# A change to a kernel

A Trainium2 kernel in raw Bass for eight cores. Each change is traced through the code before it is run; then its result is given, and at the end why.

## The inputs

From the reference program:

~~~python
D_MODEL = 1024
BATCH = 8
SEQ = 4096
DEPTH = 1
CHUNK = 64
Q_BLOCK = 128
N_MEM = 256
HEAD_DIM = 64
A_HEADS = 4
A_QK_DIM = HEAD_DIM
A_V_DIM = 2 * HEAD_DIM
B_HEADS = 8
B_DIM = HEAD_DIM
B_LEFT_CHUNKS = 8
B_BAND = B_LEFT_CHUNKS + 1
REL_CLIP = 128
C_HEADS = 4
C_DIM = 128
D_FF = 2816
ROPE_THETA = 10000.0
EPS = 1e-6
NEG = -1e30
N_BRANCH = 3
A_Q = A_HEADS * 2 * A_QK_DIM
A_V = A_HEADS * A_V_DIM
B_W = B_HEADS * B_DIM
C_W = C_HEADS * C_DIM
BRANCH_W = 512
IN_COLS = 2 * A_Q + A_V + 3 * B_W + C_W
def setup_inputs(seed: int = 0) -> dict:
    key = jax.random.key(seed)
    ks = iter(jax.random.split(key, 40))
    L, D, F = DEPTH, D_MODEL, D_FF
    def w(shape, fan_in):
        return jax.random.normal(next(ks), shape, jnp.float32) * (fan_in ** -0.5)
    def gain(shape):
        return 1.0 + 0.01 * jax.random.normal(next(ks), shape, jnp.float32)
    def small(shape, s):
        return s * jax.random.normal(next(ks), shape, jnp.float32)
    return {
        "x": jax.random.normal(next(ks), (BATCH, SEQ, D), jnp.float32),
        "mem": jax.random.normal(next(ks), (BATCH, N_MEM, D), jnp.float32),
        "ffn1_norm": gain((L, D)),
        "ffn1_wg": w((L, D, F), D),
        "ffn1_wu": w((L, D, F), D),
        "ffn1_wd": w((L, F, D), F),
        "mix_norm": gain((L, D)),
        "w_in": w((L, D, IN_COLS), D),
        "a_q_norm": gain((L, A_QK_DIM)),
        "a_k_norm": gain((L, A_QK_DIM)),
        "a_lambda": small((L, 4, A_QK_DIM), 0.1),
        "a_sub_norm": gain((L, A_V_DIM)),
        "b_q_norm": gain((L, B_DIM)),
        "b_k_norm": gain((L, B_DIM)),
        "b_rel_bias": small((L, B_HEADS, 2 * REL_CLIP + 1), 0.1),
        "mem_norm": gain((L, D)),
        "w_mem_kv": w((L, D, 2 * C_W), D),
        "c_q_norm": gain((L, C_DIM)),
        "c_k_norm": gain((L, C_DIM)),
        "w_gate": w((L, D, N_BRANCH * D), D),
        "b_gate": small((L, N_BRANCH * D), 0.01),
        "w_branch": w((L, N_BRANCH, BRANCH_W, D), BRANCH_W),
        "w_out": w((L, D, D), D),
        "ffn2_norm": gain((L, D)),
        "ffn2_wg": w((L, D, F), D),
        "ffn2_wu": w((L, D, F), D),
        "ffn2_wd": w((L, F, D), F),
        "final_norm": gain((L, D)),
    }
~~~

## The kernel

This version passes the check below. Parts that the changes do not touch are left out, as marked.

~~~python
import math
from contextlib import ExitStack
import numpy as np
import concourse.bass as bass
import concourse.mybir as mybir
from concourse.bass_utils import run_bass_kernel_spmd
F32 = mybir.dt.float32
BF16 = mybir.dt.bfloat16
AF = mybir.ActivationFunctionType
ALU = mybir.AluOpType
AX = mybir.AxisListType.X
D = 1024
SEQ = 4096
NMEM = 256
DFF = 2816
NFC = DFF // 128
T = 512
EPS = 1e-6
NSLOT = 4
SLOTW = 4096
LA = 6
LAMBDA_INIT = 0.8 - 0.6 * math.exp(-0.3 * 0)
PV_FFN1, PV_MIX, PV_FFN2, PV_FIN, PV_MEMN = 0, 8, 16, 24, 32
# ... lines 24 to 30 left out
CM_INV1024, CM_BD64, CM_C128, CM_ONES, CM_IDENT, CM_ROT, CM_MASKA, CM_ONESL, CM_ONESR, CM_SEL0, CM_SEL1 = range(11)
NCM = 11
NEG = -30000.0
SM_NEGLAM, SM_GSUB, SM_EPS, SM_ONE = 0, 1, 2, 8
CSCALE = 128.0 ** -0.5
# ... lines 36 to 60 left out
    for nm, w in units:
# ... lines 62 to 64 left out
UNITS, UOFF, WALLW = build_units()
# ... lines 66 to 97 left out
    wall = np.empty((128, WALLW), np.float32)
    for nm, w in UNITS:
# ... lines 100 to 128 left out
    cm = np.zeros((128, NCM, 128), np.float32)
# ... lines 130 to 149 left out
    pos = np.arange(S, dtype=np.float32)
# ... lines 151 to 159 left out
    bt = rel[:, idx]
    return np.ascontiguousarray(bt.transpose(1, 0, 2)).astype(np.float32)
class Dry:
    def then_inc(self, sem, value=1):
        return self
    def wait_ge(self, sem, value):
        return self
    def matmul(self, *a, **k):
        return self
    def activation(self, *a, **k):
        return self
    def copy(self, *a, **k):
        return self
    def mul(self, *a, **k):
        return self
    def tensor_tensor(self, *a, **k):
        return self
    def scalar_tensor_tensor(self, *a, **k):
        return self
# ... lines 179 to 188 left out
    def dma_start(self, *a, **k):
        return self
# ... lines 191 to 194 left out
    def wait_ge(self, name, sem, value):
        if value > self.seen.get(name, 0):
            self.seen[name] = value
            self.e.wait_ge(sem, value)
# ... lines 199 to 214 left out
    def sig(self, name, *key):
        n = self.count[name] = self.count.get(name, 0) + 1
        assert self.dry or self.value[(name, *key)] == n
        self.value[(name, *key)] = n
        return self._sem(name), 1
    def dsig(self, name, *key):
        n = self.count[name] = self.count.get(name, 0) + 16
        assert self.dry or self.value[(name, *key)] == n
        self.value[(name, *key)] = n
        return self._sem(name), 16
    def at(self, name, *key):
        return name, self._sem(name), (self.value.get((name, *key), 1) if self.dry else self.value[(name, *key)])
    def vacant(self, key, bank):
        b, n = self.need[bank]
        self.bank[key] = (bank, self.tenants[bank])
        self.tenants[bank] += 1
        self.need[bank] = (bank, self.tenants[bank])
        return f"free{b}", self._sem(f"free{b}"), n
# ... lines 233 to 237 left out
    def filled(self, key):
        return self.sig(f"full{self.bank[key][0]}", key)
    def full(self, key):
        return self.at(f"full{self.bank[key][0]}", key)
    def release(self, key):
        return self._sem(f"free{self.bank[key][0]}"), 1
    def released(self, key):
        b, n = self.bank.get(key, (0, 0))
        return f"free{b}", self._sem(f"free{b}"), n + 1
# ... lines 247 to 253 left out
    def take(self):
        b = self.banks[self.n % len(self.banks)]
        self.n += 1
        return b
JOBS = [(nm, i) for nm in ("ak", "av", "aq", "bk", "bv", "bq", "cq") for i in range(4)]
ROPED = ("ak", "aq")
TOKEN_MAJOR = ("av", "bv")
FM = [i for i, (nm, _) in enumerate(JOBS) if nm not in TOKEN_MAJOR]
RP = [i for i, (nm, _) in enumerate(JOBS) if nm in ROPED]
JOB = {j: i for i, j in enumerate(JOBS)}
JOB_CM = {"ak": CM_BD64, "aq": CM_BD64, "bk": CM_BD64, "bq": CM_BD64, "cq": CM_C128}
JOB_PV = {"ak": PV_AK, "aq": PV_AQ, "bk": PV_BK, "bq": PV_BQ, "cq": PV_CQ}
def build_program(S=SEQ, debug=False):
    NT = S // T
# ... lines 268 to 270 left out
    memT = nc.dram_tensor("memT", [D, NMEM], F32, kind="ExternalInput").ap()
    wall = nc.dram_tensor("wall", [128, WALLW], F32, kind="ExternalInput").ap()
    pvec_d = nc.dram_tensor("pvec", [128, NPV], F32, kind="ExternalInput").ap()
    cmat_d = nc.dram_tensor("cmat", [128, NCM * 128], F32, kind="ExternalInput").ap()
    cos_d = nc.dram_tensor("cosT", [128, S], F32, kind="ExternalInput").ap()
    sin_d = nc.dram_tensor("sinT", [128, S], F32, kind="ExternalInput").ap()
    btab_d = nc.dram_tensor("btab", [128, 8, 640], F32, kind="ExternalInput").ap()
    outT = nc.dram_tensor("outT", [D, S], F32, kind="ExternalOutput").ap()
    scr = nc.dram_tensor("scr", [128, WALLW], BF16, kind="Internal").ap()
# ... lines 280 to 286 left out
    x_sb = sb("x_sb", [128, 8, T], F32)
    hT = sb("hT", [128, 8, T], BF16)
    U = sb("U", [128, 24, T], BF16)
    wring = sb("wring", [128, NSLOT, SLOTW], BF16)
    cos_sb = sb("cos_sb", [128, T], F32)
    sin_sb = sb("sin_sb", [128, T], F32)
    BT = sb("BT", [128, 8, 640], BF16)
    mkT = sb("mkT", [128, 4, NMEM], BF16)
    mvc = sb("mvc", [128, 2, 4, AVW], BF16)
    cm = sb("cm", [128, NCM, 128], BF16)
# ... lines 297 to 301 left out
    ftmp = sb("ftmp", [128, 6, T], F32)
    etmp = sb("etmp", [128, 6, T], BF16)
    qn = sb("qn", [128, 2, T], BF16)
    psall = es.enter_context(nc.psum_tensor("psall", [128, 8, 512], F32))
    ps = [psall[:, i, :] for i in range(8)]
    def hid(fc):
        return U[:, fc, :]
    def C(i, m=128):
        return cm[:, i, 0:m]
# ... lines 311 to 321 left out
    ERING, BLAG = 7, 3
# ... lines 323 to 328 left out
    def a_weighted(t):
        nkb = 4 * t + 4
        plan, done = [], 0
# ... lines 332 to 343 left out
        plan[-1] += range(done, 4 * nkb)
        return plan
    Uf = U[:, 8:24, :].bitcast(F32).rearrange("p (k a) c -> p k (a c)", a=2)
    xflat = x_sb[:, :, :].rearrange("p a b -> p (a b)")
# ... lines 348 to 358 left out
    def gain(col):
        return pv[:, col:col + 1]
# ... lines 361 to 364 left out
    def job_dst(t, nm, i):
        if nm == "ak":
            return akT[:, i, t * T:(t + 1) * T]
        if nm == "aq":
            return aqT(i)
        if nm == "bk":
            return bkT[:, i, (t % 2) * T:(t % 2) * T + T]
        if nm == "bq":
            return bqT(i)
        if nm == "cq":
            return cqT(i)
        if nm == "av":
            return avc[:, t * 4 + i, :, 0:128]
        return bvc[:, (t * 4 + i) % 8, :, 0:64]
    per_tile = [f"ffn1_up{i}" for i in range(11)] + [f"ffn1_dn{dc}" for dc in range(8)]
    per_tile += ["in_ak", "in_av", "in_aq", "in_bk", "in_bv", "in_bq", "in_cq"]
    for dc in range(8):
        per_tile.append(f"gate{dc}")
        if dc % 2 == 0:
# ... lines 384 to 393 stand in the diff
    NORM_GAIN = (PV_FFN1, PV_MIX, PV_FFN2, PV_FIN)
    def b_blocks(t):
        return list(range(max(0, 4 * t - 4), 4 * t + 4))
    def b_cols(t, j):
# ... lines 398 to 400 left out
        return [(cc, j) for cc in range(4) for j in b_blocks(t)]
    def bank_of(key):
        return ps[V.bank[key][0]]
    def tick(tails):
# ... lines 405 to 418 stand in the diff
        def stat_mm(t, n, kc, square, bank=7):
            key = ("st", t, n)
            if kc == 0:
                q.wait_ge(*vacant(key, bank))
            mm = e.matmul(ps[bank][:, :], C(CM_INV1024), square, start=(kc == 0), stop=(kc == 7), skip_group_check=True)
            if kc == 7:
# ... lines 425 to 446 stand in the diff
                q.wait_ge(*vacant(key, b := nb.take()))
                q.wait_ge(*at("mksq", h))
                e.matmul(ps[b][:, 0:NMEM], C(CM_C128), sqh[:, h % 2, 0:NMEM], start=True, stop=True).then_inc(*filled(key))
            unit_end[i] = ("mk", 3)
            i = unit("mv")
            for mb in range(2):
# ... lines 453 to 459 stand in the diff
        def ffn(t, f):
            nb = Rotation(range(7))
            n_in, n_out = (0, 1) if f == 1 else (2, 3)
            for fc in range(NFC):
                if fc % 2 == 0:
                    i = unit(f"ffn{f}_up{fc // 2}")
                for part in range(2):
                    key = ("gu"[part], t, f, fc)
                    q.wait_ge(*vacant(key, b := nb.take()))
                    for kc in range(8):
                        q.wait_ge(*at("h", t, n_in, kc))
                        mm = e.matmul(ps[b][:, :], Wv(i, ((2 * (fc % 2) + part) * 8 + kc) * 128, 128), hT[:, kc, :],
                                      start=(kc == 0), stop=(kc == 7))
                    mm.then_inc(*filled(key))
                unit_end[i] = key
                if f == 1 and fc == 0 and t > 0:
                    q.wait_ge(*at("xsq", t - 1, 3, 7))
                    stat_mm(t - 1, 3, 7, U[:, 23, :])
            nb.over(range(6))
            for dc in range(8):
                i = unit(f"ffn{f}_dn{dc}")
                key = ("dn", t, f, dc)
                q.wait_ge(*vacant(key, b := nb.take()))
                for fc in range(NFC):
                    q.wait_ge(*released(("u", t, f, fc)))
                    mm = e.matmul(ps[b][:, :], Wv(i, fc * 128, 128), hid(fc), start=(fc == 0), stop=(fc == NFC - 1))
                mm.then_inc(*filled(key))
                unit_end[i] = key
                if dc >= 1:
                    q.wait_ge(*at("xsq", t, n_out, dc - 1))
                    stat_mm(t, n_out, dc - 1, U[:, 22 + (dc - 1) % 2, :])
                if f == 2 and t + 1 < NT and dc in (0, 2):
# ... lines 492 to 494 left out
            if f == 1 or t + 1 == NT:
                q.wait_ge(*at("xsq", t, n_out, 7))
                stat_mm(t, n_out, 7, U[:, 23, :])
# ... lines 498 to 503 stand in the diff
                    if ci == 0:
                        slot[nm] = unit(f"in_{nm}")
                    i = slot[nm]
                    key = ("pj", t, step)
                    q.wait_ge(*vacant(key, b := nb.take()))
                    for kc in range(8):
                        q.wait_ge(*at("h", t, 1, kc))
                        if nm in TOKEN_MAJOR:
                            mm = e.matmul(ps[b][:, :], hT[:, kc, ci * 128:(ci + 1) * 128], Wv(i, kc * 512, 512),
                                          start=(kc == 0), stop=(kc == 7))
                        else:
                            mm = e.matmul(ps[b][:, :], Wv(i, (ci * 8 + kc) * 128, 128), hT[:, kc, :],
                                          start=(kc == 0), stop=(kc == 7))
                    mm.then_inc(*filled(key))
                    unit_end[i] = key
                if step - 1 in FM:
                    key = ("hs", t, step - 1)
                    q.wait_ge(*vacant(key, b := nb.take()))
                    q.wait_ge(*at("hsq", t, step - 1))
                    e.matmul(ps[b][:, :], C(JOB_CM[JOBS[step - 1][0]]), sqh[:, FM.index(step - 1) % 2, :],
                             start=True, stop=True).then_inc(*filled(key))
                if step - 2 in RP:
                    key = ("rt", t, step - 2)
                    q.wait_ge(*vacant(key, b := nb.take()))
                    q.wait_ge(*released(("pj", t, step - 2)))
                    e.matmul(ps[b][:, :], C(CM_ROT), qn[:, RP.index(step - 2) % 2, :],
                             start=True, stop=True).then_inc(*filled(key))
        def a_tail(t, h, nb):
# ... lines 532 to 534 left out
            q.wait_ge(*vacant(key, b := nb.take()))
            q.wait_ge(*at("onorm", t, h))
            for qb in range(4):
                mm = e.matmul(ps[b][:, qb * 128:qb * 128 + 128], onorm[:, qb, :], C(CM_IDENT), start=(qb == 0),
                              stop=(qb == 3), skip_group_check=True)
            mm.then_inc(*filled(key))
            yield
        def attention_a(t, tails, nb):
# ... lines 543 to 545 left out
            def weighted(n):
# ... lines 547 to 554 left out
                for comp in range(2):
                    E = a_exp(n, comp)
                    q.wait_ge(*released(("aS", t, h, j, comp)))
                    for qb in range(qb0, 4):
                        g = 4 * comp + qb
                        mm = e.matmul(ps[g // 3][:, (g % 3) * 129:(g % 3) * 129 + 129], E[:, qb * 128:qb * 128 + 128],
# ... lines 561 to 564 left out
            for n, (h, j) in enumerate(order):
# ... lines 566 to 573 left out
                for comp in range(2):
                    rows = slice(comp * 64, comp * 64 + 64)
                    mm = e.matmul(ps[bs[comp]][:, c0:T], akT[rows, h, j * 128:(j + 1) * 128], aqT(h)[rows, c0:T],
                                  start=True, stop=not diag, skip_group_check=True)
                    if diag:
                        mm = e.matmul(ps[bs[comp]][:, c0:c0 + 128], C(CM_IDENT), C(CM_MASKA), start=False,
# ... lines 580 to 602 left out
        def attention_b(t, tails):
# ... lines 604 to 622 left out
            for n, (cc, j) in enumerate(order):
# ... lines 624 to 629 left out
                for half in range(2):
                    rows = slice(half * 64, half * 64 + 64)
                    mm = e.matmul(ps[b + half][:, 0:c1 - c0], bkT[rows, cc, (j % 8) * 128:(j % 8 + 1) * 128],
# ... lines 633 to 647 left out
        def attention_c(t, tails):
            nb = Rotation((4, 5, 6, 7))
            q.wait_ge(*at("mones"))
            q.wait_ge(*released(("mv", 1)))
            for step in range(6):
# ... lines 653 to 664 left out
                if 1 <= step < 5:
# ... lines 666 to 669 left out
                    for mb in range(2):
                        q.wait_ge(*released(("cS", t, h, mb)))
                        for qb in range(4):
                            mm = e.matmul(ps[bo + qb // 2][:, (qb % 2) * 129:(qb % 2) * 129 + 129],
# ... lines 674 to 676 left out
                if step >= 2:
                    h = step - 2
                    turn(("ctr", t, h), (h % 2) * 2, qn[:, h % 2, :], released(("cO", t, h)))
        def gates(t):
            nb = Rotation(range(7))
            for dc in range(8):
# ... lines 683 to 685 left out
                for n in range(3):
                    key = ("pg", t, dc, n)
                    q.wait_ge(*vacant(key, b := nb.take()))
                    for kc in range(8):
                        mm = e.matmul(ps[b][:, :], Wv(i, (n * 8 + kc) * 128, 128), hT[:, kc, :],
                                      start=(kc == 0), stop=(kc == 7))
                    mm.then_inc(*filled(key))
                unit_end[i] = key
                for n in range(3):
                    key = ("pb", t, dc, n)
                    q.wait_ge(*vacant(key, b := nb.take()))
                    for kc in range(4):
                        if n == 0:
                            q.wait_ge(*released(("otr", t, kc)))
                        else:
                            q.wait_ge(*released((("btr", "ctr")[n - 1], t, kc)))
                        mm = e.matmul(ps[b][:, :], Wv(ib, (((dc % 2) * 3 + n) * 4 + kc) * 128, 128), oT(n, kc),
                                      start=(kc == 0), stop=(kc == 3))
                    mm.then_inc(*filled(key))
                unit_end[ib] = key
            for dc in range(8):
# ... lines 707 to 709 left out
                q.wait_ge(*vacant(key, b := nb.take()))
                for kc in range(8):
                    q.wait_ge(*at("y", t, kc))
                    mm = e.matmul(ps[b][:, :], Wv(i, ((dc % 4) * 8 + kc) * 128, 128), yT(kc),
                                  start=(kc == 0), stop=(kc == 7))
                mm.then_inc(*filled(key))
                unit_end[i] = key
                if dc >= 1:
                    q.wait_ge(*at("xsq", t, 2, dc - 1))
# ... lines 719 to 725 stand in the diff
                    q.wait_ge(*at("x0sq" + "ad"[kc % 2], t, kc))
# ... lines 727 to 732 stand in the diff
            attention_c(t, tails)
            gates(t)
            ffn(t, 2)
    def act_program(e):
        q = Waits(e)
# ... lines 738 to 769 stand in the diff
                e.copy(out=mvc[:, mb, :, 0:128],
                       in_=bank_of(("mv", mb))[:, :].rearrange("p (a c) -> p a c", c=128)).then_inc(*release(("mv", mb)))
        def x_square(t, n, dc, key):
            q.wait_ge(*released(key))
            if dc >= 2:
                q.wait_ge(*at("statmm", t, n, dc - 2))
            e.activation(out=U[:, 22 + dc % 2, :], in_=x_sb[:, dc, :], func=AF.Square,
                         scale=1.0).then_inc(*sig("xsq", t, n, dc))
        def norm(t, n):
            key = ("st", t, n)
            q.wait_ge(*full(key))
            if n == 0 and t > 0:
                q.wait_ge(*at("h", t - 1, 2, 7))
            elif n == 3 and t + 1 < NT:
                q.wait_ge(*at("h", t + 1, 0, 7))
            elif n == 1 and t > 0:
                q.wait_ge(*at("h", t - 1, 3, 7))
            elif n > 0:
                q.wait_ge(*at("h", t, n - 1, 7))
            rstd(rn, bank_of(key)[:, :], key, "r", t, n)
        def next_square(t, kc):
# ... lines 791 to 793 left out
            e.activation(out=xnext_sq(kc), in_=xnext(kc), func=AF.Square, scale=1.0).then_inc(*sig("nsq", t, kc))
        def ffn(t, f):
            for fc in range(NFC):
                sg = ftmp[:, fc % 3, :]
                if fc >= 3:
                    q.wait_ge(*released(("u", t, f, fc - 3)))
                elif f == 1 and t > 0:
# ... lines 801 to 803 left out
                q.wait_ge(*full(("g", t, f, fc)))
                e.activation(out=sg, in_=bank_of(("g", t, f, fc))[:, :], func=AF.Exp,
                             scale=-1.0).then_inc(*sig("sig1", t, f, fc))
                q.wait_ge(*at("sig1", t, f, fc))
                e.activation(out=sg, in_=sg, func=AF.Ln, bias=one_ap, scale=1.0).then_inc(*sig("sig2", t, f, fc))
                q.wait_ge(*at("sig2", t, f, fc))
                e.activation(out=sg, in_=sg, func=AF.Exp, scale=-1.0).then_inc(*sig("sig3", t, f, fc))
            n = 1 if f == 1 else 3
            if f == 2 and t + 1 < NT:
                for kc in range(4):
                    next_square(t + 1, kc)
            for dc in range(8):
                x_square(t, n, dc, ("dn", t, f, dc))
                if f == 2 and t + 1 < NT:
                    if dc == 1:
                        for kc in range(4, 8):
                            next_square(t + 1, kc)
                    if dc == 2:
                        norm(t + 1, 0)
            if f == 1 or t + 1 == NT:
# ... lines 824 to 832 stand in the diff
                               in_=bank_of(key)[:, :].rearrange("p (a c) -> p a c", c=128)).then_inc(*release(key))
                    elif nm == "bv":
                        e.copy(out=job_dst(t, nm, ci),
                               in_=bank_of(key)[:, :].rearrange("p (a c) -> p a c", c=64)).then_inc(*release(key))
                    else:
                        m = FM.index(step)
                        if m >= 2:
                            q.wait_ge(*full(("hs", t, FM[m - 2])))
                        e.activation(out=sqh[:, m % 2, :], in_=bank_of(key)[:, :], func=AF.Square,
                                     scale=1.0).then_inc(*sig("hsq", t, step))
                if step - 1 in FM:
                    m = FM.index(step - 1)
                    q.wait_ge(*full(("hs", t, step - 1)))
                    if m >= 2:
                        q.wait_ge(*released(("pj", t, FM[m - 2])))
                    rstd(ftmp[:, m % 2, :], bank_of(("hs", t, step - 1))[:, :], ("hs", t, step - 1), "hr", t, step - 1)
        def a_tail(t, h):
# ... lines 850 to 852 left out
            e.activation(out=asm[:, 12:16], in_=asm[:, 8:12], func=AF.Ln, bias=eps_ap,
                         scale=1.0 / 128).then_inc(*sig("oln", t, h))
            q.wait_ge(*at("oln", t, h))
            e.activation(out=asm[:, 12:16], in_=asm[:, 12:16], func=AF.Exp, scale=-0.5).then_inc(*sig("or", t, h))
            yield
        def attention_a(t, tails):
            nkb = 4 * t + 4
            for h in range(4):
                for j in range(nkb):
                    c0 = max(j - 4 * t, 0) * 128
                    if h * nkb + j >= ERING:
                        ph, pj = divmod(h * nkb + j - ERING, nkb)
                        q.wait_ge(*at("apv", t, ph, pj))
                    for comp in range(2):
                        key = ("aS", t, h, j, comp)
                        q.wait_ge(*full(key))
                        e.activation(out=a_exp(h * nkb + j, comp)[:, c0:T], in_=bank_of(key)[:, c0:T],
                                     func=AF.Exp, scale=0.125).then_inc(*release(key))
# ... lines 871 to 876 left out
        def attention_b(t, tails):
            order = b_order(t)
            for n, (cc, j) in enumerate(order):
# ... lines 880 to 883 left out
                q.wait_ge(*full(("bS", t, cc, j)))
                b = V.bank[key][0]
                e.activation(out=b_exp(n)[:, :, 0:c1 - c0], in_=psall[:, b:b + 2, 0:c1 - c0], func=AF.Exp,
                             scale=0.125).then_inc(*release(key))
                tick(tails)
                tick(tails)
                if cc == 0 and j == order[-1][1]:
                    while tails:
                        tick(tails)
        def attention_c(t):
            for h in range(4):
                for mb in range(2):
                    key = ("cS", t, h, mb)
                    if h == 3:
                        q.wait_ge(*at("cpv", t, 0, mb))
                    q.wait_ge(*full(key))
                    e.activation(out=etmp[:, (2 * h + mb) % 6, :], in_=bank_of(key)[:, :], func=AF.Exp,
                                 scale=CSCALE).then_inc(*release(key))
        def gates(t):
            for dc in range(8):
                for n in range(3):
                    key = ("pg", t, dc, n)
                    gf = ftmp[:, n, :]
                    q.wait_ge(*full(key))
                    e.activation(out=gf, in_=bank_of(key)[:, :], func=AF.Exp, bias=smb[:, dc * 3 + n:dc * 3 + n + 1],
                                 scale=-1.0).then_inc(*release(key))
                    q.wait_ge(*released(key))
                    e.activation(out=gf, in_=gf, func=AF.Ln, bias=one_ap, scale=1.0).then_inc(*sig("gate2", t, dc, n))
                    if dc >= 2:
                        q.wait_ge(*at("y", t, dc - 2))
                    q.wait_ge(*at("gate2", t, dc, n))
                    e.activation(out=etmp[:, (dc * 3 + n) % 6, :], in_=gf, func=AF.Exp,
                                 scale=-1.0).then_inc(*sig("gate3", t, dc, n))
            for dc in range(8):
# ... lines 918 to 924 stand in the diff
                    q.wait_ge(*at(f"xl{kc // 4}", t))
                    e.activation(out=U[:, kc, :], in_=x_sb[:, kc, :], func=AF.Square,
# ... lines 927 to 933 stand in the diff
            attention_c(t)
            gates(t)
            ffn(t, 2)
    def dve_program(e):
        q = Waits(e)
        def setup():
            e.memset(eps_ap, EPS).then_inc(*sig("eps"))
            e.memset(one_ap, 1.0).then_inc(*sig("ones"))
# ... lines 942 to 954 left out
                                op=ALU.mult).then_inc(*sig("lammul", g))
            for g in range(2):
                q.wait_ge(*at("lammul", g))
                e.reduce_sum(out=sm[:, 4 + g:5 + g], in_=lamt[:, 64 * g:64 * g + 64], axis=AX).then_inc(*sig("lamsum", g))
# ... lines 959 to 972 stand in the diff
                                       in1=ftmp[:, h % 2, 0:NMEM], op0=ALU.mult,
# ... lines 974 to 982 stand in the diff
                src = xnext(kc) if n == 0 and t > 0 else x_sb[:, kc, :]
                e.scalar_tensor_tensor(out=dst, in0=src, scalar=gain(NORM_GAIN[n] + kc), in1=rn,
                                       op0=ALU.mult, op1=ALU.mult).then_inc(*sig("h", t, n, kc))
        def ffn(t, f):
            for fc in range(NFC):
# ... lines 988 to 991 left out
                q.wait_ge(*full(ku))
                q.wait_ge(*released(kg))
# ... lines 994 to 998 left out
            for dc in range(8):
                key = ("dn", t, f, dc)
                q.wait_ge(*full(key))
                if f == 1 and t > 0:
                    q.wait_ge(*at(f"xl{dc // 4}", t))
                e.scalar_tensor_tensor(out=x_sb[:, dc, :], in0=bank_of(key)[:, :], scalar=0.5, in1=x_sb[:, dc, :],
                                       op0=ALU.mult, op1=ALU.add).then_inc(*release(key))
                if f == 2 and t + 1 < NT and 3 <= dc <= 5:
                    norm(t + 1, 0, range(8)[3 * dc - 9:3 * dc - 6])
            if f == 1 or t + 1 == NT:
# ... lines 1009 to 1014 stand in the diff
                    key = ("pj", t, step - 1)
                    dst = job_dst(t, nm, ci)
                    if nm in ROPED:
                        k = RP.index(step - 1)
                        dst = qn[:, k % 2, :]
                        if k >= 2:
                            q.wait_ge(*full(("rt", t, RP[k - 2])))
                            q.wait_ge(*at("t1", t, RP[k - 2]))
                    q.wait_ge(*at("hr", t, step - 1))
                    e.scalar_tensor_tensor(out=dst, in0=bank_of(key)[:, :], scalar=gain(JOB_PV[nm]),
                                           in1=ftmp[:, m % 2, :], op0=ALU.mult, op1=ALU.mult).then_inc(*release(key))
                if step - 2 in RP:
                    i = step - 2
                    nm, ci = JOBS[i]
                    t1, t2 = ftmp[:, 2 + RP.index(i) % 2, :], ftmp[:, 4, :]
                    key = ("rt", t, i)
                    q.wait_ge(*at("sin", t))
                    q.wait_ge(*full(key))
                    if RP.index(i) >= 1:
                        q.wait_ge(*at("rope", t, RP[RP.index(i) - 1]))
                    e.tensor_tensor(out=t2, in0=bank_of(key)[:, :], in1=sin_sb[:, :], op=ALU.mult).then_inc(*release(key))
                    q.wait_ge(*at("t1", t, i))
                    q.wait_ge(*released(key))
                    e.tensor_tensor(out=job_dst(t, nm, ci), in0=t1, in1=t2, op=ALU.add).then_inc(*sig("rope", t, i))
        def a_tail(t, h):
# ... lines 1040 to 1042 left out
            e.tensor_copy(out=oraw[:, 6:8, :].rearrange("p b c -> p (b c)"),
                          in_=ps[2][:, 0:258]).then_inc(*release(("ao", t, h, 1)))
            for x in range(2):
                q.wait_ge(*released(("ao", t, h, x)))
# ... lines 1047 to 1069 left out
            for qb in range(4):
                if qb == 2 and h == 3:
                    yield
                mm = e.scalar_tensor_tensor(out=onorm[:, qb, :], in0=odiff[:, qb, :], scalar=asm[:, 12 + qb:13 + qb],
# ... lines 1074 to 1114 left out
        def attention_b(t, tails):
            order = b_order(t)
            q.wait_ge(*at("btexp"))
            for n, (cc, j) in enumerate(order):
                qlo, qhi, c0, c1 = b_cols(t, j)
                E = b_exp(n)[:, :, 0:c1 - c0]
# ... lines 1121 to 1131 left out
        def attention_c(t, tails):
            while tails:
                tick(tails)
            for step in range(6):
                if 1 <= step < 5:
# ... lines 1137 to 1144 left out
                    q.wait_ge(*full(("ctr", t, h - 2) if h >= 2 else ("btr", t, 2 + h)))
# ... lines 1146 to 1148 left out
                if step >= 2:
                    key = ("ctr", t, step - 2)
                    q.wait_ge(*full(key))
                    e.tensor_copy(out=oT(2, step - 2), in_=bank_of(key)[:, :]).then_inc(*release(key))
        def gates(t):
            fa, fb = ftmp[:, 3, :], ftmp[:, 4, :]
            for dc in range(8):
                for n in range(3):
                    key = ("pb", t, dc, n)
                    q.wait_ge(*at("gate3", t, dc, n))
                    q.wait_ge(*full(key))
# ... lines 1160 to 1165 left out
                    if n == 1:
                        q.wait_ge(*released(("pb", t, dc, 0)))
                        q.wait_ge(*released(key))
                        e.tensor_tensor(out=fa, in0=fa, in1=fb, op=ALU.add).then_inc(*sig("ysum", t, dc))
                q.wait_ge(*released(key))
                e.tensor_tensor(out=yT(dc), in0=fa, in1=fb, op=ALU.add).then_inc(*sig("y", t, dc))
            for dc in range(8):
                key = ("po", t, dc)
                q.wait_ge(*full(key))
                e.tensor_tensor(out=x_sb[:, dc, :], in0=bank_of(key)[:, :], in1=x_sb[:, dc, :],
# ... lines 1176 to 1182 stand in the diff
                    q.wait_ge(*at(f"xl{kc // 4}", t))
                    e.tensor_tensor(out=U[:, kc, :], in0=x_sb[:, kc, :], in1=x_sb[:, kc, :],
                                    op=ALU.mult).then_inc(*sig("x0sqd", t, kc))
# ... lines 1186 to 1191 stand in the diff
            attention_c(t, tails)
            gates(t)
# ... lines 1194 to 1214 stand in the diff
                    q.wait_ge(*at("y", t - 1, 7))
                q.wait_ge(*at("cos", t))
# ... lines 1217 to 1245 stand in the diff
            e.dma_start(out=sin_sb[:, :], in_=sin_d[:, t * T:(t + 1) * T]).then_inc(*dsig("sin", t))
        def next_x(t, kcs):
            for kc in kcs:
                e.dma_start(out=xnext(kc), in_=xsrc[:, kc, t * T:(t + 1) * T]).then_inc(*dsig(f"xn{kc}", t))
        def store(t, hf):
# ... lines 1251 to 1275 stand in the diff
            q.wait_ge(*at(f"st{hf}", NT - 1))
    dry = Dry()
    for program in (pe_program, act_program, dve_program, pool_program, sp_program):
        program(dry)
# ... lines 1280 to 1301 left out
def make_core_inputs(inputs, b, S=SEQ, shared=None):
    x = np.asarray(inputs["x"])
    mem = np.asarray(inputs["mem"])
    d = dict(shared)
    d["xT"] = np.ascontiguousarray(x[b, :S].T)
    d["memT"] = np.ascontiguousarray(mem[b].T)
    return d
def make_shared(inputs, S=SEQ):
    inp = {k: np.asarray(v, dtype=np.float32) for k, v in inputs.items() if k not in ("x", "mem")}
    cmat, cosT, sinT = build_consts(S)
    return {
        "wall": build_wall(inp),
# ... lines 1314 to 1319 left out
def kernel(**inputs):
    x = np.asarray(inputs["x"])
    B, S, _ = x.shape
# ... lines 1323 to 1330 left out
~~~

## The check

Each version is built for the chip and then run in the instruction-level simulator with its race detector on. The run must end, and the outputs must be finite and agree with the reference within bounds. A version can fail by a data race, a semaphore race, a deadlock, NaN or inf, wrong values, a read of memory that it has not written, or a refusal by the build. The simulator fills memory that was never written with NaN and refuses most reads of bytes that still belong to an earlier tile.

## Change 1, to the kernel above

~~~diff
--- before.py
+++ after.py
@@ -384,10 +384,30 @@
             per_tile.append(f"br{dc // 2}")
     per_tile += ["wo0", "wo1"]
     per_tile += [f"ffn2_up{i}" for i in range(11)] + [f"ffn2_dn{dc}" for dc in range(8)]
-    stream = ["mk", "mv"] + per_tile * NT
-    PT = len(per_tile)
     UIDX = {nm: k for k, (nm, w) in enumerate(UNITS)}
+    UOFF["mem"] = (0, 2 * 8 * NMEM)
+    stream = []
+    for t in range(NT):
+        for nm in per_tile:
+            if t == 0 and nm == "in_ak":
+                stream.append((t, "mem"))
+            stream.append((t, nm))
+            if t == 0 and nm == "in_cq":
+                stream += [(t, "mk"), (t, "mv")]
+    place = {u: i for i, u in enumerate(stream)}
     unit_end = {}
+    def home(nm):
+        return UIDX[nm] % 3
+    def is_cast(i):
+        t, nm = stream[i]
+        return nm != "mem" and (nm in ("mk", "mv") or t <= home(nm))
+    def is_kept(i):
+        t, nm = stream[i]
+        return nm not in ("mem", "mk", "mv") and t == home(nm) and t + 1 < NT
+    i_mem = place[0, "mem"]
+    memx = wring[:, i_mem % NSLOT, :].bitcast(F32).rearrange("p (k s) -> p k s", k=8)
+    memh = U[:, 16:20, :].rearrange("p a (b s) -> p (a b) s", b=2)
+    memsq = U[:, 20:24, :].rearrange("p a (b s) -> p (a b) s", b=2)
     V = Values()
     sig, dsig, at = V.sig, V.dsig, V.at
     vacant, beside, filled, full, release, released = V.vacant, V.beside, V.filled, V.full, V.release, V.released
@@ -405,14 +425,22 @@
         for g in list(tails):
             if next(g, "end") == "end":
                 tails.remove(g)
+    def landed(i):
+        return at(("cast" if is_cast(i) else "w") + str(i % NSLOT), i)
+    def slot_waits(q, i):
+        k = i - NSLOT
+        if k >= 0:
+            q.wait_ge(*(at("mh", 7) if k == i_mem else full(unit_end[k])))
+            if is_kept(k):
+                q.wait_ge(*at(f"kept{k % NSLOT}", k))
     def pe_program(e):
         q = Waits(e)
         pos = [0]
         def unit(name):
             i = pos[0]
-            assert stream[i] == name, (stream[i], name)
+            assert stream[i][1] == name, (stream[i], name)
             pos[0] += 1
-            q.wait_ge(*at(f"w{i % NSLOT}", i))
+            q.wait_ge(*landed(i))
             return i
         def Wv(i, off, n):
             return wring[:, i % NSLOT, off:off + n]
@@ -425,22 +453,23 @@
                 mm.then_inc(*filled(key))
             else:
                 mm.then_inc(*sig("statmm", t, n, kc))
+        def memory_norm(b):
+            key = ("ms",)
+            pos[0] += 1
+            q.wait_ge(*vacant(key, b))
+            for kc in range(8):
+                q.wait_ge(*at("msq", kc // 4))
+                mm = e.matmul(ps[b][:, 0:NMEM], C(CM_INV1024), memsq[:, kc, :], start=(kc == 0), stop=(kc == 7))
+            mm.then_inc(*filled(key))
         def memory():
             nb = Rotation(range(8))
-            q.wait_ge(*at("cm"))
-            key = ("ms",)
-            q.wait_ge(*vacant(key, b := nb.take()))
-            for kc in range(8):
-                q.wait_ge(*at("msq", kc // 4))
-                mm = e.matmul(ps[b][:, 0:NMEM], C(CM_INV1024), U[:, kc, 0:NMEM], start=(kc == 0), stop=(kc == 7))
-            mm.then_inc(*filled(key))
             i = unit("mk")
             for h in range(4):
                 key = ("mk", h)
                 q.wait_ge(*vacant(key, b := nb.take()))
                 for kc in range(8):
                     q.wait_ge(*at("mh", kc))
-                    mm = e.matmul(ps[b][:, 0:NMEM], Wv(i, (h * 8 + kc) * 128, 128), hT[:, kc, 0:NMEM],
+                    mm = e.matmul(ps[b][:, 0:NMEM], Wv(i, (h * 8 + kc) * 128, 128), memh[:, kc, :],
                                   start=(kc == 0), stop=(kc == 7))
                 mm.then_inc(*filled(key))
                 key = ("mkst", h)
@@ -453,7 +482,7 @@
                 key = ("mv", mb)
                 q.wait_ge(*vacant(key, b := nb.take()))
                 for kc in range(8):
-                    mm = e.matmul(ps[b][:, :], hT[:, kc, mb * 128:(mb + 1) * 128], Wv(i, kc * 512, 512),
+                    mm = e.matmul(ps[b][:, :], memh[:, kc, mb * 128:(mb + 1) * 128], Wv(i, kc * 512, 512),
                                   start=(kc == 0), stop=(kc == 7))
                 mm.then_inc(*filled(key))
             unit_end[i] = ("mv", 1)
@@ -498,6 +527,8 @@
         def projections(t):
             nb = Rotation(range(8))
             slot = {}
+            if t == 0:
+                memory_norm(nb.take())
             for step in range(len(JOBS) + 2):
                 if step < len(JOBS):
                     nm, ci = JOBS[step]
@@ -719,7 +750,7 @@
                     stat_mm(t, 2, dc - 1, U[:, 22 + (dc - 1) % 2, :])
             q.wait_ge(*at("xsq", t, 2, 7))
             stat_mm(t, 2, 7, U[:, 23, :])
-        memory()
+        q.wait_ge(*at("cm"))
         for t in range(NT):
             if t == 0:
                 for kc in range(8):
@@ -727,6 +758,8 @@
                     stat_mm(t, 0, kc, U[:, kc, :])
             ffn(t, 1)
             projections(t)
+            if t == 0:
+                memory()
             tails, nb = [], Rotation((3, 4, 5, 6, 7))
             attention_a(t, tails, nb)
             attention_b(t, tails)
@@ -738,32 +771,26 @@
         def setup():
             q.wait_ge(*at("lamsum", 1))
             e.activation(out=sm[:, 6:8], in_=sm[:, 4:6], func=AF.Exp).then_inc(*sig("lamexp"))
-            for hh in range(2):
-                q.wait_ge(*at("bt", hh))
-                stg = xflat[:, 0:2560].rearrange("p (h c) -> p h c", h=4)
-                e.mul(out=BT[:, hh * 4:(hh + 1) * 4, :], in_=stg, mul=8.0).then_inc(*sig("btcopy", hh))
-            q.wait_ge(*at("btmask", 1))
-            e.activation(out=BT[:, :, :], in_=BT[:, :, :], func=AF.Exp, scale=0.125).then_inc(*sig("btexp"))
         def rstd(out, p, key, name, *event):
             e.activation(out=out, in_=p, func=AF.Ln, bias=eps_ap, scale=1.0).then_inc(*release(key))
             q.wait_ge(*released(key))
             e.activation(out=out, in_=out, func=AF.Exp, scale=-0.5).then_inc(*sig(name, *event))
-        def memory():
-            q.wait_ge(*at("memx"))
-            for g in range(2):
-                e.activation(out=U[:, 4 * g:4 * g + 4, 0:NMEM], in_=x_sb[:, 4 * g:4 * g + 4, 0:NMEM],
-                             func=AF.Square, scale=1.0).then_inc(*sig("msq", g))
-            q.wait_ge(*at("ones"))
+        def memory_norm():
             q.wait_ge(*full(("ms",)))
             rstd(rn[:, 0:NMEM], bank_of(("ms",))[:, 0:NMEM], ("ms",), "mr")
+        def memory_square():
+            q.wait_ge(*landed(i_mem))
+            for g in range(2):
+                e.activation(out=memsq[:, 4 * g:4 * g + 4, :], in_=memx[:, 4 * g:4 * g + 4, :],
+                             func=AF.Square, scale=1.0).then_inc(*sig("msq", g))
+        def memory():
             for h in range(4):
                 key = ("mk", h)
                 q.wait_ge(*full(key))
                 e.activation(out=sqh[:, h % 2, 0:NMEM], in_=bank_of(key)[:, 0:NMEM], func=AF.Square,
                              scale=1.0).then_inc(*sig("mksq", h))
                 q.wait_ge(*full(("mkst", h)))
-                if h >= 2:
-                    q.wait_ge(*released(("mk", h - 2)))
+                q.wait_ge(*released(("mk", h - 2) if h >= 2 else ("pj", 0, FM[h - 2])))
                 rstd(ftmp[:, h % 2, 0:NMEM], bank_of(("mkst", h))[:, 0:NMEM], ("mkst", h), "mkr", h)
             for mb in range(2):
                 q.wait_ge(*full(("mv", mb)))
@@ -824,9 +851,17 @@
                 norm(t, n)
         def projections(t):
             for step in range(len(JOBS) + 1):
+                if t == 0 and step == 1:
+                    memory_norm()
                 if step < len(JOBS):
                     nm, ci = JOBS[step]
                     key = ("pj", t, step)
+                    if t == 0 and nm in TOKEN_MAJOR:
+                        hb = 4 * TOKEN_MAJOR.index(nm) + ci
+                        q.wait_ge(*at("btmask", 1))
+                        bexp = e.activation(out=BT[:, hb, :], in_=BT[:, hb, :], func=AF.Exp, scale=1.0)
+                        if hb == 7:
+                            bexp.then_inc(*sig("btexp"))
                     q.wait_ge(*full(key))
                     if nm == "av":
                         e.copy(out=job_dst(t, nm, ci),
@@ -918,7 +953,6 @@
                 x_square(t, 2, dc, ("po", t, dc))
             norm(t, 2)
         setup()
-        memory()
         for t in range(NT):
             if t == 0:
                 for kc in range(0, 8, 2):
@@ -927,7 +961,11 @@
                                  scale=1.0).then_inc(*sig("x0sqa", t, kc))
                 norm(t, 0)
             ffn(t, 1)
+            if t == 0:
+                memory_square()
             projections(t)
+            if t == 0:
+                memory()
             tails = []
             attention_a(t, tails)
             attention_b(t, tails)
@@ -959,14 +997,16 @@
             q.wait_ge(*at("lamexp"))
             e.scalar_tensor_tensor(out=sm[:, SM_NEGLAM:SM_NEGLAM + 1], in0=sm[:, 7:8], scalar=-LAMBDA_INIT,
                                    in1=sm[:, 6:7], op0=ALU.add, op1=ALU.subtract).then_inc(*sig("neglam"))
-            q.wait_ge(*at("btcopy", 1))
+        def mask_bias():
+            q.wait_ge(*at("bt"))
             e.memset(BT[64:128, :, 0:64], NEG).then_inc(*sig("btmask", 0))
             e.memset(BT[0:64, :, 4 * 128 + 64:4 * 128 + 128], NEG).then_inc(*sig("btmask", 1))
-        def memory():
+        def memory_norm():
             q.wait_ge(*at("mr"))
             for kc in range(8):
-                e.scalar_tensor_tensor(out=hT[:, kc, 0:NMEM], in0=x_sb[:, kc, 0:NMEM], scalar=gain(PV_MEMN + kc),
+                e.scalar_tensor_tensor(out=memh[:, kc, :], in0=memx[:, kc, :], scalar=gain(PV_MEMN + kc),
                                        in1=rn[:, 0:NMEM], op0=ALU.mult, op1=ALU.mult).then_inc(*sig("mh", kc))
+        def memory():
             for h in range(4):
                 q.wait_ge(*at("mkr", h))
                 e.scalar_tensor_tensor(out=mkT[:, h, :], in0=bank_of(("mk", h))[:, 0:NMEM], scalar=gain(PV_CK),
@@ -974,9 +1014,7 @@
                                        op1=ALU.mult).then_inc(*release(("mk", h)))
         def norm(t, n, kcs=range(8)):
             q.wait_ge(*at("r", t, n))
-            if n == 0 and t == 0:
-                q.wait_ge(*full(("mv", 1)))
-            elif n == 0:
+            if n == 0 and t > 0:
                 q.wait_ge(*full(("u", t - 1, 2, NFC - 1)))
             for kc in kcs:
                 dst = hT[:, kc, :] if n < 3 else Uf[:, kc, :]
@@ -1009,6 +1047,10 @@
                 norm(t, 1 if f == 1 else 3)
         def projections(t):
             for step in range(len(JOBS) + 2):
+                if t == 0 and step == 2:
+                    mask_bias()
+                if t == 0 and step == 5:
+                    memory_norm()
                 if step - 1 in FM:
                     nm, ci = JOBS[step - 1]
                     m = FM.index(step - 1)
@@ -1176,7 +1218,6 @@
                                 op=ALU.add).then_inc(*release(key))
             norm(t, 2)
         setup()
-        memory()
         for t in range(NT):
             if t == 0:
                 for kc in range(1, 8, 2):
@@ -1186,6 +1227,8 @@
                 norm(t, 0)
             ffn(t, 1)
             projections(t)
+            if t == 0:
+                memory()
             tails = []
             attention_a(t, tails)
             attention_b(t, tails)
@@ -1194,21 +1237,15 @@
             ffn(t, 2)
     def pool_program(e):
         q = Waits(e)
-        done = [0]
-        def cast_to(k):
-            while done[0] <= min(k, len(UNITS) - 1):
-                i = done[0]
-                o, w = UOFF[UNITS[i][0]]
-                if i >= LA:
-                    q.wait_ge(*at(f"w{(i - LA) % NSLOT}", i - LA))
-                e.dma_start(out=scr[:, o:o + w], in_=wall[:, o:o + w]).then_inc(*dsig(f"cast{i % LA}", i))
-                done[0] += 1
-        e.dma_start(out=cm[:, :, :], in_=cmat_d.rearrange("p (a b) -> p a b", a=NCM)).then_inc(*dsig("cm"))
-        cast_to(LA - 1)
-        for t in range(NT):
-            for k, i in enumerate(RP):
-                if t == 0:
-                    cast_to(UIDX[f"in_{JOBS[i][0]}"] + 2 + LA)
+        def load(i):
+            if is_cast(i):
+                slot_waits(q, i)
+                o, w = UOFF[stream[i][1]]
+                e.dma_start(out=wring[:, i % NSLOT, 0:w], in_=wall[:, o:o + w]).then_inc(*dsig(f"cast{i % NSLOT}", i))
+        def rope(t, nm):
+            for i in range(4):
+                i = JOB[nm, i]
+                k = RP.index(i)
                 if k >= 2:
                     q.wait_ge(*at("rope", t, RP[k - 2]))
                 elif t > 0:
@@ -1217,29 +1254,33 @@
                 q.wait_ge(*released(("pj", t, i)))
                 e.tensor_tensor(out=ftmp[:, 2 + k % 2, :], in0=qn[:, k % 2, :], in1=cos_sb[:, :],
                                 op=ALU.mult).then_inc(*sig("t1", t, i))
-            if t == 0:
-                cast_to(len(UNITS) - 1)
+        e.dma_start(out=cm[:, :, :], in_=cmat_d.rearrange("p (a b) -> p a b", a=NCM)).then_inc(*dsig("cm"))
+        for i, (t, nm) in enumerate(stream):
+            if i == 1:
+                q.wait_ge(*at("xl0", 0))
+                q.wait_ge(*at("xl1", 0))
+            k = i - NSLOT
+            if k >= 0 and stream[k][1] == "mem" or t > 0 and stream[k][1] == "in_ak":
+                rope(stream[k][0], "ak")
+            elif stream[k][1] == "in_aq":
+                rope(stream[k][0], "aq")
+            load(i)
+            if (t, nm) == (0, "mem"):
+                e.dma_start(out=BT[:, :, :], in_=btab_d).then_inc(*dsig("bt"))
     def sp_program(e):
         q = Waits(e)
         e.dma_start(out=pv[:, :], in_=pvec_d[:, 0:PV_LAM]).then_inc(*dsig("pv"))
         e.dma_start(out=lamv, in_=pvec_d[:, PV_LAM:NPV]).then_inc(*dsig("lam"))
-        for hh in range(2):
-            if hh == 1:
-                q.wait_ge(*at("btcopy", 0))
-            stg = xflat[:, 0:2560].rearrange("p (h c) -> p h c", h=4)
-            e.dma_start(out=stg, in_=btab_d[:, hh * 4:(hh + 1) * 4, :]).then_inc(*dsig("bt", hh))
-        q.wait_ge(*at("btcopy", 1))
-        e.dma_start(out=x_sb[:, :, 0:NMEM], in_=memT.rearrange("(k p) s -> p k s", p=128)).then_inc(*dsig("memx"))
         xsrc = xT.rearrange("(k p) s -> p k s", p=128)
         def tile_data(t):
             for hf in range(2):
-                if t == 0:
-                    q.wait_ge(*at("mh", 4 * hf + 3))
-                    q.wait_ge(*at("msq", hf))
-                else:
+                if t > 0:
                     store(t - 1, hf)
                 e.dma_start(out=x_sb[:, 4 * hf:4 * hf + 4, :],
                             in_=xsrc[:, 4 * hf:4 * hf + 4, t * T:(t + 1) * T]).then_inc(*dsig(f"xl{hf}", t))
+            if t > 0:
+                rotations(t)
+        def rotations(t):
             if t > 0:
                 q.wait_ge(*at("rope", t - 1, RP[-1]))
             e.dma_start(out=cos_sb[:, :], in_=cos_d[:, t * T:(t + 1) * T]).then_inc(*dsig("cos", t))
@@ -1251,25 +1292,38 @@
             q.wait_ge(*at("h", t, 3, 4 * hf + 3))
             e.dma_start(out=outT.rearrange("(k p) s -> p k s", p=128)[:, 4 * hf:4 * hf + 4, t * T:(t + 1) * T],
                         in_=Uf[:, 4 * hf:4 * hf + 4, :]).then_inc(*dsig(f"st{hf}", t))
-        for i, nm in enumerate(stream):
-            t, p = divmod(i - 2, PT)
-            if i == 4:
-                tile_data(0)
-            elif t > 0 and p == 5:
-                tile_data(t)
-            if t >= 0 and t + 1 < NT:
-                if p == per_tile.index("ffn2_up3"):
+        def load(i):
+            t, nm = stream[i]
+            o, w = UOFF[nm]
+            slot_waits(q, i)
+            if nm == "mem":
+                e.dma_start(out=memx, in_=memT.rearrange("(k p) s -> p k s", p=128)).then_inc(*dsig(f"w{i % NSLOT}", i))
+            else:
+                k = place[home(nm), nm]
+                q.wait_ge(*at(f"kept{k % NSLOT}", k))
+                e.dma_start(out=wring[:, i % NSLOT, 0:w], in_=scr[:, o:o + w]).then_inc(*dsig(f"w{i % NSLOT}", i))
+        def keep(i):
+            if i >= 0 and is_kept(i):
+                o, w = UOFF[stream[i][1]]
+                q.wait_ge(*landed(i))
+                e.dma_start(out=scr[:, o:o + w], in_=wring[:, i % NSLOT, 0:w]).then_inc(*dsig(f"kept{i % NSLOT}", i))
+        tile_data(0)
+        for i, (t, nm) in enumerate(stream):
+            if i - place[t, per_tile[0]] == 5:
+                if t == 0:
+                    rotations(0)
+                else:
+                    tile_data(t)
+            if t + 1 < NT:
+                if nm == "ffn2_up3":
                     q.wait_ge(*at("y", t, 7))
                     next_x(t + 1, range(5))
-                elif p == per_tile.index("ffn2_dn4"):
+                elif nm == "ffn2_dn4":
                     q.wait_ge(*released(("u", t, 2, NFC - 1)))
                     next_x(t + 1, range(5, 8))
-            o, w = UOFF[nm]
-            if i < len(UNITS):
-                q.wait_ge(*at(f"cast{i % LA}", i))
-            if i >= NSLOT:
-                q.wait_ge(*full(unit_end[i - NSLOT]))
-            e.dma_start(out=wring[:, i % NSLOT, 0:w], in_=scr[:, o:o + w]).then_inc(*dsig(f"w{i % NSLOT}", i))
+            if not is_cast(i):
+                load(i)
+            keep(i - 2)
         for hf in range(2):
             store(NT - 1, hf)
         for hf in range(2):
~~~

### Trace

1. Hunks in order.
- Setup: `stream` becomes (t, name) pairs with "mem" before in_ak and mk, mv after in_cq in tile 0. It adds `home`, `is_cast`, `is_kept`, and views `memx` (wring slot), `memh` (U 16:20), `memsq` (U 20:24).
- `landed`, `slot_waits`: semaphores cast0..3, w0..3, kept0..3.
- PE: `memory_norm` at the start of projections(0); `memory()` after projections(0); the cm wait stays first.
- ACT: the BT scaling and the wait on "ones" go. `memory_square`, `memory_norm` and eight per-head exps of BT arrive.
- DVE: `mask_bias` at step 2, `memory_norm` at step 5, `memory()` after projections; the waits on btcopy and mv go.
- Pool: casts f32 `wall` straight into wring, ropes at fixed stream places, loads BT.
- SP: x first, mem into the ring, `keep` writes slots to `scr`, later tiles read `scr`.

2. Stream numbers. per_tile has 11+8+7+12+2+19 = 59 names. In tile 0 ffn1 takes 0..18, mem 19, in_ak 20, av 21, aq 22, bk 23, bv 24, bq 25, cq 26, mk 27, mv 28, gate0 29. PE adds one to `pos` in `memory_norm` when it is 19, then consumes 20..26, and `memory()` takes 27, 28. The names match the assert. mem has no `unit_end`, and `slot_waits` treats k == 19 apart with `at("mh", 7)`. `home` is never called for "mem", since both predicates test the name first.

3. Shapes. memx is slot 3, 4096 bf16 = 2048 fp32 = 8 x 256. memh and memsq are 4 x 512 = 8 x 256 bf16. All fit. The wall-to-wring and btab-to-BT DMAs cast and are issued from Pool, the queue the Trainium skill requires for a cast; SP's x, mem, `keep` and scr loads keep one dtype.

4. Does a slot get overwritten early? Load i waits `full(unit_end[i-4])` and, if kept, `kept`. Slot 3 for mem: SP waits dn4 of ffn1 and kept3 for 15, if kept. Slot 3 for bk (23): Pool waits mh 7; that DVE pass follows mr, which follows ms, which follows msq, so ACT's read of memx is also behind it. No reader is left.

5. Can two DMAs in flight share a semaphore? cast{s} and w{s}: the next load in slot s waits for PE's use of the former, which waited for its landing. kept{s}: the next tenant's load waits for the kept write. One in flight per name, and each name has one issuing engine. A later tile's read of scr waits for kept of `place[home(nm), nm]`, issued earlier by SP itself. mk and mv are never read from scr.

6. Deadlock in tile 0? Pool's load(j) needs kept(j-4), issued in SP's iteration j-2, after SP loads no later than j-2, which wait on units no later than j-6. At i = 19 SP has already run `keep(15)` (iteration 17). `keep(17)` follows mem's load in iteration 19, and load(21) waits for kept 17 only if 17 is kept. No cycle.

7. Ropes. At i = 23 k = 19 is mem, so rope(0,"ak") runs before load(23). It needs pj 3 released: DVE step 4, hr 3 from ACT step 4, which first waits pj 4 (av, loaded at 21) and btmask. btmask comes from DVE step 2, which needs only bt, issued by Pool at i = 19. Then load(23) waits mh 7 from DVE step 5; its own needs are t1 of jobs 0..2, already issued. At i = 26 rope(0,"aq") needs hr 11 at ACT step 12, behind pj 12 of bk, loaded at 23. For i < 4 the negative index of `stream[k]` names ffn2_dn units, so no rope fires.

8. Later tiles. Rope ak runs at in_bv, when ak, av, aq, bk are issued; rope aq at in_cq. SP's tile_data at p = 5 waits on norm 3 of the tile before, while units p = 0..4 are available as before; kept of p = 0..2 is already issued. At i = 46 SP waits y(0,7), which needs units up to 40 and so kept up to 36, done at iteration 38. dn4 (58) waits u 21 of unit 53, whose load needs kept 49 from iteration 51. Nothing circular appears.

9. Removed waits. Does ACT read eps_ap early without "ones"? ACT's setup waits `lamsum` 1, issued by DVE after both memsets in program order; the Trainium skill describes the DVE queue as strict FIFO, with updates fired on completion. Covered. The old norm(0,0) wait on mv guarded hT, which memory no longer uses.

10. rn. ACT's `memory_norm` overwrites rn at step 1. DVE's norm(0,1) read it; ACT's step 0 waited pj 0, whose matmuls waited `h` 0..7. Ordered.

11. U. memsq covers hid 20, 21 and the square slots 22, 23. ACT's norm(0,1) waited st(0,1), finished after every dn and stat matmul, so the readers are gone. memh 16..19 is written after mr, later still. Do aqT, bqT, cqT fall in U 16:24 while memh lives? Their definitions are left out, so this stays open. Attention's ACT writes come after ACT saw mv 1 full, when PE has finished reading memh.

12. ftmp and sqh in `memory()`. For h = 0, 1 ACT waits released pj of FM[-2], FM[-1]; they are the 18th and 19th indices of FM, slots 0 and 1, matching h % 2. sqh slots: ACT already waited hs of job 27, and PE runs in order, so both earlier readers are done. For h = 2, 3 the mkst and mk waits cover them.

13. BT. One DMA, masked after `at("bt")`, then exps with scale 1.0 of the unscaled table; formerly 8 x then 0.125, the same value. exp(-30000) is 0. Only head 7 signals; is head 0 covered? ACT is strict FIFO, so btexp follows all eight. DVE waits btexp before attention_b.

14. x_sb. tile_data(0) no longer waits. The staging of the bias and memory in x_sb is gone, so no printed reader or writer precedes it. The places of lamv and lamt are left out; if they lay in x_sb the load would race, but no printed line says so.

15. PSUM. ms takes the rotation's first bank through `vacant` and is released by ACT's Ln; memory's mk, mkst and mv take `vacant` too. Sharing of a bank is ordered.

16. Weighing: the printed lines give no cycle, no unguarded slot and no unwritten read. The riskiest access is the load of bk into memx's slot, closed by `at("mh", 7)`. The residue is the unseen layout of U and lamv. The forecast is that it passes.

Verdict before the run: it passes the check (chance of passing: 71 in 100).

### Result

The version passed the check. It also gave the right result on a Trainium2 chip.

## Why change 1 passed

A near version failed with a data race:

~~~text
RaceCondition: Single-core race (core 0)
WRITE(ftmp) without proper synchronization with prior op READ(ftmp) which is DVE instruction #129, but this WRITE is only synchronized with DVE instructions through #128.
Prior Instruction I-36327 : DVE TensorScalarPtr out=[dt.bfloat16@U_set+5120:[[12288, 128], [1, 512]]] in=[dt.float32@psall_set+2048:[[4096, 128], [1, 512]], dt.float32@pv_set+69:[[200, 128], [1, 1]], dt.float32@ftmp_set:[[3072, 128], [1, 512]]] op0=AluOpType.mult reverse0=False op1=AluOpType.mult reverse1=False apply_transpose=False is_tensor_scalar_addr=False is_scalar_tensor_tensor=True is_tensor_tensor_scan=False negate_second_output=False  update:S[s_free4]++1
[cut]
~~~

From that version to this one:

~~~diff
--- before.py
+++ after.py
@@ -791,6 +791,5 @@
                              scale=1.0).then_inc(*sig("mksq", h))
                 q.wait_ge(*full(("mkst", h)))
-                if h >= 2:
-                    q.wait_ge(*released(("mk", h - 2)))
+                q.wait_ge(*released(("mk", h - 2) if h >= 2 else ("pj", 0, FM[h - 2])))
                 rstd(ftmp[:, h % 2, 0:NMEM], bank_of(("mkst", h))[:, 0:NMEM], ("mkst", h), "mkr", h)
             for mb in range(2):
~~~

ACT's `memory()` now runs after `projections(0)`, and its `rstd(ftmp[:, h % 2, 0:NMEM], ...)` for h = 0 and 1 writes slots that the last two normalised jobs use. The line that keeps this right is `q.wait_ge(*released(("mk", h - 2) if h >= 2 else ("pj", 0, FM[h - 2])))`. FM holds 20 jobs, so FM[-2] and FM[-1] are jobs 26 and 27, with m = 18 and 19, slots 0 and 1.

The near version had only `if h >= 2`. Its message names a DVE read of `ftmp_set` at offset 0, bank 4 (`s_free4`). Counting takes from `nb` before pj 26 gives 1 + 26 + 17 + 8 = 52, and 52 mod 8 = 4, so job 26 fits. Jobs 2, 10 and 22 also fall in bank 4 and slot 0, but ACT's last wait on a pj release, at step 28, was for FM[17], job 25, which covers them and fits "only synchronized ... through #128". The message as printed does not show the write, but the one line that differs adds a wait only before the `rstd` of h = 0 and 1, and slot 0 is that of h = 0.

The rule comes from the code and the message: ACT must be ordered after the DVE instruction that reads a slot before rewriting it, for instance by a wait for the increment of that instruction or of a later one on DVE. In the earlier kernel `memory()` ran before every projection, so no pj had yet read those slots.

The trace in hindsight. The forecast was right. Step 12 decided it: it named the wait on FM[-2] and FM[-1] and matched their slots to `h % 2`. Step 16 ranked the load of bk into `memx`'s slot as riskiest; that order is sound, but the near run shows the `ftmp` wait as a line that had to be there. Steps 11 and 14 left the places of `aqT`, `bqT`, `cqT`, `lamv` and `lamt` open because those lines are left out. The pass settles them for the simulator, and the right result on the chip agrees; the message also puts job 26's output at `U_set+5120`, which is slot 10 and outside `memh`.

To carry over. When a block that uses rotating scratch slots is moved behind another that uses the same slots, check its first trips: a guard such as `if h >= 2` that was enough at the start must now wait for the last readers in the block ahead, unless an earlier wait already covers them.
